# A change to a kernel

A Trainium2 kernel in Tile. Each change is traced through the code before it is run; then its result is given, and at the end why.

## The inputs

From the reference program:

~~~python
D_MODEL = 1024
BATCH = 1
SEQ = 1024
DEPTH = 1
DEC_BATCH = 8
DEC_SEQ = 4
PAST_LEN = 8192
PAGE_SIZE = 128
N_META = 16
CHUNK = 128
M_HEADS = 4
M_DK = D_MODEL // 8
M_DV = D_MODEL // 4
M_QK = M_HEADS * M_DK
M_V = M_HEADS * M_DV
M_CONV = 4
S_INNER = 2 * D_MODEL
S_HEADDIM = 64
S_HEADS = S_INNER // S_HEADDIM
S_GROUPS = 4
S_STATE = 128
S_CONV = 4
S_XBC = S_INNER + 2 * S_GROUPS * S_STATE
D_FF = 2816
F_CONV = 3
ALPHA = (2 * DEPTH) ** 0.25
BETA = (8 * DEPTH) ** -0.25
LN_EPS = 1e-5
RMS_EPS = 1e-5
IN_SPLITS = (2 * M_QK, M_V, M_V, M_HEADS, M_HEADS, S_INNER, S_XBC, S_HEADS, 2 * D_MODEL)
D_IN = 2 * M_QK + 2 * M_V + 2 * M_HEADS + S_INNER + S_XBC + S_HEADS + 2 * D_MODEL
kernel_name = 'mlstm_ssd_gated_hybrid_step'
_first_inputs = setup_inputs
_narrow_inputs = setup_inputs
~~~

The reference program's inputs, by name, type and shape:

~~~text
x_prompt: float32 [1, 1024, 1024]
x_sample: float32 [8, 4, 1024]
state_mlstm_conv: float32 [1, 8, 3, 1024]
state_mlstm_C: float32 [1, 8, 4, 128, 256]
state_mlstm_n: float32 [1, 8, 4, 128]
state_mlstm_m: float32 [1, 8, 4]
state_ssm_conv: float32 [1, 8, 3, 3072]
state_ssm: float32 [1, 8, 32, 64, 128]
state_ffn_conv: float32 [1, 8, 2, 5632]
meta_tokens: float32 [16, 1024]
ln0_g: float32 [1024]
ln0_b: float32 [1024]
w_in: float32 [1, 1024, 10280]
b_mlstm_if: float32 [1, 8]
w_mlstm_conv: float32 [1, 4, 1024]
b_mlstm_conv: float32 [1, 1024]
mlstm_norm_g: float32 [1, 1024]
w_proj_a: float32 [1, 1024, 1024]
w_ssm_conv: float32 [1, 4, 3072]
b_ssm_conv: float32 [1, 3072]
ssm_dt_bias: float32 [1, 32]
ssm_A_log: float32 [1, 32]
ssm_D: float32 [1, 32]
ssm_norm_g: float32 [1, 2048]
w_proj_b: float32 [1, 2048, 1024]
w_out: float32 [1, 1024, 1024]
ln1_g: float32 [1, 1024]
ln1_b: float32 [1, 1024]
w_up: float32 [1, 1024, 5632]
w_ffn_conv: float32 [1, 3, 5632]
b_ffn_conv: float32 [1, 5632]
w_down: float32 [1, 2816, 1024]
ln2_g: float32 [1, 1024]
ln2_b: float32 [1, 1024]
~~~

## The kernel

This version passes the check below. Parts that the changes do not touch are left out, as marked.

~~~python
from contextlib import ExitStack
import concourse.bass as bass
import concourse.tile as tile
from concourse import mybir
from concourse.masks import make_identity
from concourse._compat import with_exitstack
F32 = mybir.dt.float32
F32R = mybir.dt.float32r
I32 = mybir.dt.int32
AF = mybir.ActivationFunctionType
ALU = mybir.AluOpType
PSUM = bass.MemoryType.PSUM
DRAM = bass.MemoryType.DRAM
NMETA, NS, NB, NI = 16, 32, 8, 4
NA = NMETA + NS
T = 1072
CUT = 14
TC = T - CUT
TF = TC - 2
KD = 8
CHUNKS = [(0, NA)] + [(NA + 128 * c, 128) for c in range(8)]
NT = [(0, 358), (358, 358), (716, 356)]
NTC = [(0, 354), (354, 352), (706, 352)]
NTF = [(0, 352), (352, 352), (704, 352)]
NEG = -1.0e30
ALPHA = 2.0 ** 0.25
# ... lines 27 to 33 stand in the diff
LNPOS = 3
WAHEAD = 150
@with_exitstack
def kernel_body(ctx, tc, I, O):
    nc = tc.nc
    V, S, G, PE = nc.vector, nc.scalar, nc.gpsimd, nc.tensor
    dma = nc.sync.dma_start
    const = ctx.enter_context(tc.tile_pool(name="const", bufs=1))
    wp = ctx.enter_context(tc.tile_pool(name="wp", bufs=2))
# ... lines 43 to 48 stand in the diff
        return pr.tile([128, 512], F32, tag="r", name="rps")
    xd = dr.tile([KD, 128, TC], F32, name="xd")
    vd = dr.tile([T, 1024], F32, name="vd")
    hd = dr.tile([8, 128, TC], F32, name="hd")
# ... lines 53 to 58 stand in the diff
    ebtd = dr.tile([32, T], F32, name="ebtd")
    mdecd = dr.tile([4, 16], F32, name="mdecd")
    sdecd = dr.tile([32, 16], F32, name="sdecd")
    ident = const.tile([128, 128], F32, name="ident")
    make_identity(nc, ident)
    ones = const.tile([128, 128], F32, name="ones")
    V.memset(ones, 1.0)
    def cload(name, shape):
# ... lines 67 to 73 stand in the diff
                    fill=NEG, base=0, channel_multiplier=-1)
    ms = ms.rearrange("p (b i) -> p b i", i=NI)
    G.affine_select(out=ms, in_=ms, pattern=[[-NI, NB], [0, NI]], compare_op=ALU.is_ge,
                    fill=NEG, base=0, channel_multiplier=1)
    mm_ = maskA[:, 0:NMETA]
    G.affine_select(out=mm_, in_=mm_, pattern=[[1, NMETA]], compare_op=ALU.is_ge,
# ... lines 80 to 86 stand in the diff
    G.affine_select(out=bm[0:32], in_=bm[0:32], pattern=[[NI, NB]], compare_op=ALU.is_ge,
# ... lines 88 to 97 stand in the diff
        a = pool.tile(shape, F32, tag="rs_a", name="rs_a")
        h = pool.tile(shape, F32, tag="rs_h", name="rs_h")
        V.tensor_scalar(ti, x.bitcast(I32), 1, None, op0=ALU.logical_shift_right)
        V.tensor_scalar(y, ti, -1.0, float(0x5F3759DF), op0=ALU.mult, op1=ALU.add)
        V.tensor_scalar(h, x, -0.5, None, op0=ALU.mult)
        cur = y.bitcast(F32)
        for _ in range(3):
            if shape[1] == 1:
                V.scalar_tensor_tensor(a, cur, cur, h, op0=ALU.mult, op1=ALU.mult)
            else:
                V.tensor_tensor(a, cur, cur, ALU.mult)
                V.tensor_tensor(a, a, h, ALU.mult)
            V.scalar_tensor_tensor(out, a, 1.5, cur, op0=ALU.add, op1=ALU.mult)
            cur = out
    def split(hi, lo, src):
        S.activation(hi, src, AF.Copy)
        V.tensor_tensor(lo, src, hi.bitcast(F32), ALU.subtract)
    def wload(src, kk=KD, cols=128, pool=wp, tag="w", scale=None, sbufs=None, bufs=None):
        with tc.high_priority(0 if tag == "v" else WAHEAD):
            st = pool.tile([128, kk, cols], F32, tag=tag + "s", name="wst", bufs=sbufs or bufs)
            dma(st, src)
            if scale is not None:
                V.tensor_tensor(st, st, scale[:, :, None].to_broadcast([128, kk, cols]), ALU.mult)
            hi = pool.tile([128, kk, cols], F32R, tag=tag + "h", name="whi", bufs=bufs)
            lo = pool.tile([128, kk, cols], F32R, tag=tag + "l", name="wlo", bufs=bufs)
            split(hi, lo, st)
        return hi, lo
    def mm3(out, ah, al, bh, bl, start, stop):
        PE.matmul(out, ah, bh, start=start, stop=False)
        PE.matmul(out, ah, bl, start=False, stop=False)
        PE.matmul(out, al, bh, start=False, stop=stop)
    def gemm(w, nts, rhs, evac, kk=KD, alloc=gps):
        wh, wl = w
        for j, (t0, n) in enumerate(nts):
            ps = alloc()
            for k in range(kk):
                a, b = rhs(k, t0, n)
                mm3(ps[:, 0:n], wh[:, k, :], wl[:, k, :], a, b, k == 0, k == kk - 1)
            evac(j, t0, n, ps[:, 0:n])
    def gemm_wide(units, nts, rhs, kk=KD):
        ps = [[alloc() for _ in nts] for _, alloc in zip(units, (gps, rps))]
        for k in range(kk):
            for (w, _), pu in zip(units, ps):
                for (t0, n), p in zip(nts, pu):
                    a, b = rhs(k, t0, n)
                    mm3(p[:, 0:n], w[0][:, k, :], w[1][:, k, :], a, b, k == 0, k == kk - 1)
        for (_, evac), pu in zip(units, ps):
            for j, (t0, n) in enumerate(nts):
                evac(j, t0, n, pu[j][:, 0:n])
    def a_cols(pool, src, p=128):
        t = pool.tile([p, NA], F32, tag="acol", name="acol", bufs=3)
        S.copy(t[:, 0:NS], src[:, NMETA:NA])
        S.copy(t[:, NS:NA], src[:, 0:NMETA])
        return t
    def stack3(dst, src, tail):
        a, b = (32, 64) if tail == "lh" else (64, 32)
        S.activation(dst[0:32], src, AF.Copy)
        S.activation(dst[b:b + 32], src, AF.Copy)
        V.tensor_tensor(dst[a:a + 32], src, dst[0:32].bitcast(F32), ALU.subtract)
    def win7(ap):
        return ap[:, 0:56].rearrange("p (b x) -> p b x", x=7)
    def smp(ap):
        return ap.rearrange("p (b i) -> p b i", i=NI)
    xp_cm = tc.tile_pool(name="xp", bufs=1, side="right")
    xp = xp_cm.__enter__()
    xh = xp.tile([128, KD, T], F32R, name="xh")
    xl = xp.tile([128, KD, T], F32R, name="xl")
# ... lines 165 to 168 left out
    def win_load(m):
        return wload(I["win"][m].rearrange("p (k c) -> p k c", c=128))
    with ExitStack() as c0:
        p0 = c0.enter_context(tc.tile_pool(name="p0", bufs=2))
# ... lines 173 to 181 left out
        def norm_in(c, t0, n):
            xt = xts.pop(c)
            st = p0.tile([128, 2, 6], F32, tag="bst", name="bst")
            for j in range(2):
                V.bn_stats(st[:n, j], xt[:n, j * 512:(j + 1) * 512])
            mv = p0.tile([128, 2], F32, tag="mv", name="mv")
            V.bn_aggr(mv[:n], st[:n])
            ve = p0.tile([128, 1], F32, tag="ve", name="ve")
            V.tensor_scalar(ve[:n], mv[:n, 1:2], EPS, None, op0=ALU.add)
            rs = p0.tile([128, 1], F32, tag="rs", name="rs")
            rsqrt(p0, rs[:n], ve[:n], [n, 1])
            V.tensor_scalar(xt[:n], xt[:n], mv[:n, 0:1], rs[:n], op0=ALU.subtract, op1=ALU.mult)
            xf = p0.tile([128, KD, 128], F32, tag="xf", name="xf")
            for q in range(2):
                ps = rps()
                for k in range(4):
                    kk = 4 * q + k
                    PE.transpose(ps[:, k * 128:k * 128 + n], xt[:n, kk * 128:(kk + 1) * 128], ident[:n, :n])
                for k in range(4):
                    kk = 4 * q + k
                    S.activation(xf[:, kk, 0:n], ps[:, k * 128:k * 128 + n], AF.Identity,
                                 scale=ln0[:, kk, 0:1], bias=ln0[:, kk, 1:2])
# ... lines 204 to 206 left out
        def v_tile(half, wv, t0, n):
            ps = gps()
            for k in range(KD):
                a, b = x_rhs(k, t0, n)
                wh, wl = wv[k // 2]
# ... lines 212 to 227 left out
        ln1 = cload("ln1", [128, KD, 2])
# ... lines 229 to 231 left out
        mg = cload("mg", [128, 8])
        sg = cload("sg", [128, 16])
        Dc = cload("Dc", [128, 16])
        V.tensor_scalar(mcw, mcw, 0.5, None, op0=ALU.mult)
        V.tensor_scalar(scw, scw, 0.5, None, op0=ALU.mult)
        V.tensor_scalar(fcw[:, 0:22, :], fcw[:, 0:22, :], 0.5, None, op0=ALU.mult)
        V.tensor_scalar(mg, mg, 0.5, None, op0=ALU.mult)
        def rows(nm, p=96):
# ... lines 240 to 253 left out
        wh, wl = wgt
        for j, (t0, n) in enumerate(NT):
# ... lines 256 to 274 left out
        V.tensor_scalar(A1, A3, cf, None, op0=ALU.mult)
# ... lines 276 to 338 left out
        w_ = A2[64:96]
# ... lines 340 to 345 left out
        for R, tk in ((R1, tk1), (R2, tk2)):
# ... lines 347 to 367 left out
        for c, (t0, n) in enumerate(CHUNKS):
# ... lines 369 to 372 left out
    def run(steps):
        for _ in steps:
            pass
# ... lines 376 to 378 left out
        for j, nt in enumerate(nts):
            gemm(w, [nt], rhs, lambda _, *a, j=j: evac(j, *a))
            yield
    def gate_steps(m):
        w = win_load(M_GT + m)
        def evac(j, t0, n, ps):
            t = evt(n)
            S.activation(t, ps, AF.Tanh, scale=0.5)
            dma(gd[m, :, t0:t0 + n], t)
# ... lines 388 to 391 left out
        si = pool.tile([128, NB, 3], F32, tag="si", name="si", bufs=2)
# ... lines 393 to 395 left out
        def evac(j, t0, n, ps):
            if j == 0:
                S.copy(u[:, 59:75], ps[:, 0:NMETA])
                S.copy(win7(u)[:, :, 3:7], smp(ps[:, NMETA:NA]))
                S.copy(u[:, 75:27 + n], ps[:, NA:n])
            else:
                S.copy(u[:, 27 + t0:27 + t0 + n], ps)
        for j, _ in enumerate(gemm_steps(w, NT, x_rhs, evac)):
            if j < 2:
                yield
        so = pool.tile([128, 27], F32, tag="so", name="so", bufs=2)
# ... lines 407 to 409 left out
        cv = pool.tile([128, 1096], F32, tag="cv", name="cv")
# ... lines 411 to 416 left out
        for d, lo, hi in ((dst[:, 0:NMETA], 56, 72), (dst[:, NA:T], 72, 1096)):
# ... lines 418 to 421 left out
    with ExitStack() as c1:
        mp = c1.enter_context(tc.tile_pool(name="mp", bufs=1))
        def mtile(shape, tag, bufs=1, nm=None):
# ... lines 425 to 437 left out
                to = mtile([128, TC], "to", 2)
                def evac(_, t0, n, ps, to=to):
                    S.activation(to[:, t0:t0 + n], ps, AF.Tanh, scale=0.5)
# ... lines 441 to 443 left out
        def mlstm(h, q, k):
            nm = mtile([128, T], "nm", 2)
# ... lines 446 to 463 left out
            for c, (t0, n) in enumerate(CHUNKS):
# ... lines 465 to 471 left out
                P = mtile([128, 128], "P", 2)
# ... lines 473 to 475 left out
                kw = mtile([128, 128], "kw", 2)
# ... lines 477 to 519 left out
                bst = mtile([128, 6], "bst", 2)
# ... lines 521 to 524 left out
        def mlstm_out(h, hs, mvs, to):
            ve = mtile([128, 9], "ve")
            rs = mtile([128, 9], "rsd")
# ... lines 528 to 534 left out
            for j in range(2):
                for c0_, cn in ((0, 1), (1, 4), (5, 4)):
# ... lines 537 to 541 left out
                    if c0_ == 0:
                        a, lo, hi = to[j][:, 0:NA - CUT], CUT, NA
                    else:
                        s0 = CHUNKS[c0_][0] - CUT
                        a, lo, hi = to[j][:, s0:s0 + 512], 0, 512
# ... lines 547 to 549 left out
        to = o_units(0)
        for h in range(4):
            st = mlstm(h, *qk)
            if h:
                to = o_units(h)
# ... lines 555 to 557 left out
        for _ in range(GATES[0]):
            run(gate_steps(next(gates)))
    with ExitStack() as c2:
        sp = c2.enter_context(tc.tile_pool(name="sp", bufs=1))
        def stile(shape, tag, bufs=1):
# ... lines 563 to 575 left out
        def weave(rec, work, n):
            rec = list(rec)
            done = 0
            for k, step in enumerate(rec):
                step()
                to = n * (k + 1) // len(rec)
                for _ in range(to - done):
                    next(work, None)
                done = to
            run(work)
        def ssd(g, xs, bc):
            st = {}
            def begin(c):
# ... lines 589 to 602 left out
                for i in range(8):
                    S.activation(dec[:n, i, 0:n], dec[:n, i, 0:n], AF.Exp,
                                 bias=tk2[:n, c, g * 8 + i:g * 8 + i + 1], scale=1.0)
# ... lines 606 to 630 left out
                    st["tmp"] = stile([128, 4, NS], "tmps")
# ... lines 632 to 642 left out
                yi = stile([128, 512], "S", 2)
# ... lines 644 to 656 left out
                V.tensor_tensor(st["tmp"][:, :, o:o + 16].rearrange("p m (j i) -> p m j i", i=NI),
                                eps_.rearrange("p (m j x) -> p m j x", j=4, x=32)[:, :, :, 0:NI],
                                E[:, :, NMETA + o:NMETA + o + 16].rearrange("p m (j i) -> p m j i", i=NI), ALU.mult)
# ... lines 660 to 669 left out
            def end(c):
# ... lines 671 to 679 left out
                tmp = stile([128, 4, 128], "tmp")
                if c == 0:
                    V.tensor_copy(tmp[:, :, 0:NMETA], iv[:, :, 0:NMETA])
                    V.tensor_tensor(tmp[:, :, NMETA:n], st["tmp"], iv[:, :, NMETA:n], ALU.add)
# ... lines 684 to 691 left out
                Sn = stile([128, 512], "S", 2)
# ... lines 693 to 707 left out
            for r in range(2):
                yield lambda r=r: sample(r)
                yield lambda r=r: sample_states(r)
            for c in range(9):
                if c < 8:
                    yield lambda c=c: begin(c + 1)
                yield lambda c=c: end(c)
        sums = {}
        def z_steps(g, xs):
            sqa = None
            for i in range(4):
                w = win_load(M_Z + 4 * g + i)
                y = xs[i][:, CUT:T]
                def evac(j, t0, n, ps, y=y):
                    tt = evt(n)
                    S.activation(tt, ps, AF.Tanh, scale=0.5)
                    V.scalar_tensor_tensor(tt, tt, 1.0, ps, op0=ALU.add, op1=ALU.mult)
                    V.tensor_tensor(y[:, t0:t0 + n], y[:, t0:t0 + n], tt, ALU.mult)
                for j, _ in enumerate(gemm_steps(w, NTC, xc_rhs, evac)):
                    if j < 2:
                        yield
                dma(yd[4 * g + i], y)
                sq = stile([128, TC], "u", 2)
                S.activation(sq, y, AF.Square)
                if i:
                    V.tensor_tensor(sq, sq, sqa, ALU.add)
                sqa = sq
                yield
            sums[g] = sqa
        def z_norm(g):
            sqa = sums.pop(g)
            sps = rps()
            V.memset(sps[:, 0:1], 1.0)
            for c, (t0, n) in enumerate(CHUNKS):
                a = max(t0 - CUT, 0)
                n = t0 + n - CUT - a
                PE.matmul(sps[:n, c:c + 1], sqa[:, a:a + n], ones[:, 0:1], start=True, stop=True)
            ve = stile([128, 9], "ve")
            V.tensor_scalar(ve, sps[:, 0:9], 1.0 / 512, 4 * EPS, op0=ALU.mult, op1=ALU.add)
            rs = stile([128, 9], "rsd")
            rsqrt(sp, rs, ve, [128, 9])
            tps = rps()
            PE.transpose(tps[:9, 0:128], rs, ident)
            rt = stile([9, 128], "rt")
            V.tensor_copy(rt, tps[:9, 0:128])
            dma(rd[g:g + 1, 0:NA - CUT], rt[0:1, 0:NA - CUT])
            dma(rd[g:g + 1, NA - CUT:TC].rearrange("o (c t) -> (o c) t", t=128), rt[1:9])
        def work(g, xs, nxt, nbc, n_gates):
            if g:
                yield from z_steps(g - 1, xs)
            for i in range(4):
                if g < 3:
                    for j, _ in enumerate(xs_steps(g + 1, i, nxt)):
                        if j == 1 and g and i == 0:
                            z_norm(g - 1)
                        yield
            if g < 3:
                yield from bc_steps(g + 1, nbc)
            for k in range(n_gates):
                for j, _ in enumerate(gate_steps(next(gates))):
                    if j == 1 and g == 3 and k == 0:
                        z_norm(g - 1)
                    yield
        xs, bc, old = [], [], None
        for i in range(4):
            run(xs_steps(0, i, xs))
        run(bc_steps(0, bc))
        for g in range(4):
            nxt, nbc = [], []
            units = 4 * (g > 0) + 6 * (g < 3) + GATES[1 + g]
            weave(ssd(g, xs, bc), work(g, old, nxt, nbc, GATES[1 + g]), 3 * units)
            old, xs, bc = xs, nxt, nbc
# ... lines 780 to 792 stand in the diff
        if mul is not None:
            V.tensor_tensor(f, f, mul, ALU.mult)
        return pair_of(f)
    def pair_of(f):
        hi, lo = ptile(F32R, "ph"), ptile(F32R, "pl")
        split(hi, lo, f)
        return hi, lo
    def prhs(pairs):
        return lambda k, t0, n: (pairs[k][0][:, t0:t0 + n], pairs[k][1][:, t0:t0 + n])
# ... lines 802 to 1002 stand in the diff
        dma(t, I["ln2"][q:q + 1].rearrange("o e -> (o e)").partition_broadcast(128))
        gb.append(t)
    def norm_stats(t0, n, q, st):
        ps = rps()
        for k in range(4):
            PE.transpose(ps[:n, k * 128:(k + 1) * 128], acc[4 * q + k][:, t0:t0 + n], ident)
# ... lines 1009 to 1024 stand in the diff
            if last and q == 0:
                V.scalar_tensor_tensor(o[:n, h], pss[q][:n], mv[:n, 0:1], gb[0][:n, h], op0=ALU.subtract, op1=ALU.mult)
                V.scalar_tensor_tensor(o[:n, h], o[:n, h], rs[:n], gb[1][:n, h], op0=ALU.mult, op1=ALU.add)
            else:
                S.activation(o[:n, h], pss[q][:n], AF.Identity, scale=rs[:n], bias=nb[:n])
                (V if q or last else G).tensor_tensor(o[:n, h], o[:n, h], gb[0][:n, h], ALU.mult)
                (V if last else G).tensor_tensor(o[:n, h], o[:n, h], gb[1][:n, h], ALU.add)
            if last:
# ... lines 1033 to 1039 stand in the diff
        early.append((st, norm_stats(*(ready + otiles)[0][0:2], 0, st)))
    def norm_next():
        if not early:
            norm_begin()
        st, ps = early.pop()
        t0, n, r0 = ready.pop(0)
        norm_out(t0, n, r0, st, [ps, norm_stats(t0, n, 1, st)], not otiles and len(ready) < 2)
    for nt in NTL:
        for m in range(8):
            hi, lo = ws[m // 2]
            gemm((hi[:, m % 2], lo[:, m % 2]), [nt], prhs(acts), down_evac(m), kk)
            if m % 2 and ready:
# ... lines 1052 to 1058 stand in the diff
_OUTS = {
    "yall": (TF, 1024), "mco": (8, 128, 27), "sco": (24, 128, 27), "fco": (44, 128, 18),
    "pC": (4, 128, 257), "sC": (4, 128, NB * 257), "mo": (4, 9), "pS": (4, 128, 512), "sS": (4, 128, NB * 512),
}
def _inputs(np, d):
    A = {k: np.asarray(v) for k, v in d.items()}
    z = lambda *s: np.zeros(s, np.float32)
    out = {}
    out["xall"] = np.concatenate([A["meta_tokens"], A["x_sample"].reshape(NS, 1024), A["x_prompt"][0]], 0)
    def blocks(w):
        k, m = w.shape
        return w.reshape(k // 128, 128, m // 128, 128).transpose(2, 1, 0, 3).reshape(m // 128, 128, k)
    w = A["w_in"][0]
# ... lines 1072 to 1080 left out
    out["ln1"] = np.stack([cols(A["ln1_g"][0]), cols(A["ln1_b"][0])], 2)
    out["ln2"] = np.stack([A["ln2_g"][0], A["ln2_b"][0]])
    taps = lambda w_, b_: np.stack([cols(r) for r in w_[0]] + [cols(b_[0])], 2)
# ... lines 1084 to 1086 left out
    out["mg"] = cols(A["mlstm_norm_g"][0])
    out["sg"] = cols(A["ssm_norm_g"][0])
    out["Dc"] = cols(np.repeat(A["ssm_D"][0], 64))
    cst = lambda s: s[0].reshape(NB, s.shape[2], -1, 128).transpose(2, 3, 0, 1).reshape(-1, 128, NB * s.shape[2])
# ... lines 1091 to 1094 left out
    out["caug"] = cn.transpose(1, 2, 0, 3).reshape(4, 128, NB * 257)
    out["m0T"] = A["state_mlstm_m"][0].T
    out["s0T"] = A["state_ssm"][0].reshape(NB, 4, 512, 128).transpose(1, 3, 0, 2).reshape(4, 128, NB * 512)
    out["wpa"] = blocks(A["w_proj_a"][0])
    out["wpb"] = blocks(A["w_proj_b"][0]).reshape(8, 128, 2, 1024).transpose(0, 2, 1, 3)
    out["wout"] = blocks(A["w_out"][0])
    out["wup"] = blocks(A["w_up"][0])
    out["wdn"] = blocks(A["w_down"][0])
    return {k: np.ascontiguousarray(v) for k, v in out.items()}
def _outputs(np, r):
    y = r["yall"]
    mco = lambda a: (a[:, :, 0:3].transpose(2, 0, 1).reshape(1, 1, 3, -1),
                     a[:, :, 3:].reshape(-1, 128, NB, 3).transpose(2, 3, 0, 1).reshape(1, NB, 3, -1))
    pm, sm = mco(r["mco"])
# ... lines 1109 to 1111 left out
    sf = f[:, :, 2:].reshape(-1, 128, NB, 2).transpose(2, 3, 0, 1).reshape(1, NB, 2, -1)
    pC = r["pC"]
    sC = r["sC"].reshape(4, 128, NB, 257).transpose(2, 0, 1, 3)
    pS = r["pS"].transpose(0, 2, 1).reshape(1, 1, 32, 64, 128)
    sS = r["sS"].reshape(4, 128, NB, 512).transpose(2, 0, 3, 1).reshape(1, NB, 32, 64, 128)
    res = (y[NS:].reshape(1, 1024, 1024), y[:NS].reshape(NB, NI, 1024),
           pm, pC[None, None, :, :, 0:256], pC[None, None, :, :, 256], r["mo"][:, 8].reshape(1, 1, 4), psc, pS, pf,
           sm, sC[None, ..., 0:256], sC[None, ..., 256], r["mo"][:, 0:8].T[None], ssc, sS, sf)
    return tuple(np.ascontiguousarray(a) for a in res)
def _build(arrays):
    import concourse.bacc as _bacc
    import concourse.tile as _tile
    from concourse import mybir as _mybir
    nc = _bacc.Bacc("TRN2", target_bir_lowering=False, num_devices=1)
    I = {k: nc.dram_tensor(f"in_{k}", a.shape, _mybir.dt.from_np(a.dtype), kind="ExternalInput").ap()
         for k, a in arrays.items()}
    O = {k: nc.dram_tensor(f"out_{k}", s, F32, kind="ExternalOutput").ap() for k, s in _OUTS.items()}
    with _tile.TileContext(nc) as tc:
        kernel_body(tc, I, O)
# ... lines 1131 to 1138 left out
~~~

## The check

Each version is built for the chip and then run in the instruction-level simulator with its race detector on. The run must end, and the outputs must be finite and agree with the reference within bounds. A version can fail by a data race, a semaphore race, a deadlock, NaN or inf, wrong values, a read of memory that it has not written, or a refusal by the build. The simulator fills memory that was never written with NaN and refuses most reads of bytes that still belong to an earlier tile. Tile gives a tile its slot at its first write; tiles of one tag take their slots in the order in which the code first writes them, while other ready work may be reordered; a deadlock over slots is found when the kernel is built. The race detector takes semaphore waits and drains, with what follows from them, as order. Queue order serves between TensorE's matmuls and transposes, except in the row-tile case below; on another engine it does not order a compute instruction's write after an earlier compute instruction's read, whatever the distance. It also counts as data races, when nothing orders them, two engines on one PSUM bank and 32-partition quadrant, reads included; two matmuls from different row tiles of one tiling mode into one bank and quadrant; and two Pool instructions in which different Q7 cores both read or both write the same 16 partitions, the cores being counted from each operand's start partition. A wait on an engine's compute instruction covers its earlier compute instructions. Most reads of SBUF or PSUM bytes last written under another tensor's name are refused, padding included.

## Change 1, to the kernel above

~~~diff
--- before.py
+++ after.py
@@ -27,7 +27,11 @@
 EPS = 1e-5
 QS = 128.0 ** -0.5
 M_QK, M_O, M_Z, M_XS, M_B, M_C, M_GT = 0, 8, 16, 32, 48, 52, 56
-FPARTS = [3, 3, 3, 3, 3, 2, 2, 3]
+HC = 530
+HP = [(0, 266), (266, 264)]
+PLAIN = 2
+AHEAD = 5
+FPARTS = [6, 6, 6, 4]
 NTL = [(0, 352), (352, 352), (704, 352)]
 GATES = (0, 6, 2, 2, 6)
 PW = 1076
@@ -43,6 +47,8 @@
     pg = ctx.enter_context(tc.tile_pool(name="pg", bufs=3, space=PSUM))
     pr = ctx.enter_context(tc.tile_pool(name="pr", bufs=5, space=PSUM))
     dr = ctx.enter_context(tc.tile_pool(name="dr", bufs=1, space=DRAM))
+    rc_cm = tc.tile_pool(name="rc", bufs=1, side="right")
+    rc = rc_cm.__enter__()
     def gps():
         return pg.tile([128, 512], F32, tag="g", name="gps")
     def rps():
@@ -53,6 +59,8 @@
     yd = dr.tile([16, 128, TC], F32, name="yd")
     gd = dr.tile([16, 128, TC], F32, name="gd")
     rd = dr.tile([4, TC], F32, name="rd")
+    x1d = dr.tile([KD, 128, TF], F32, name="x1d")
+    fd = dr.tile([22, 128, TF], F32, name="fd")
     negMd = dr.tile([4, T], F32, name="negMd")
     wind = dr.tile([4, T], F32, name="wind")
     btd = dr.tile([32, T], F32, name="btd")
@@ -67,7 +75,7 @@
         t = const.tile(shape, F32, name="c_" + name)
         dma(t, I[name])
         return t
-    maskA = const.tile([NA, NA], F32, name="maskA")
+    maskA = rc.tile([NA, NA], F32, name="maskA")
     G.memset(maskA, 0.0)
     ms = maskA[:, NMETA:NA]
     G.affine_select(out=ms, in_=ms, pattern=[[1, NS]], compare_op=ALU.is_ge,
@@ -80,7 +88,7 @@
                     fill=NEG, base=NS, channel_multiplier=-1)
     G.affine_select(out=mm_, in_=mm_, pattern=[[0, NMETA]], compare_op=ALU.is_ge,
                     fill=NEG, base=-NS, channel_multiplier=1)
-    bm = const.tile([96, NB], F32, name="bm")
+    bm = rc.tile([96, NB], F32, name="bm")
     G.memset(bm, 1.0)
     G.affine_select(out=bm[0:32], in_=bm[0:32], pattern=[[-NI, NB]], compare_op=ALU.is_ge,
                     fill=0.0, base=0, channel_multiplier=1)
@@ -88,10 +96,10 @@
                     fill=0.0, base=NI - 1, channel_multiplier=-1)
     V.tensor_copy(bm[32:64], bm[0:32])
     V.tensor_copy(bm[64:96], bm[0:32])
-    tk1 = const.tile([128, 9, 12], F32, name="tk1")
-    tk2 = const.tile([128, 9, 96], F32, name="tk2")
-    mdec = const.tile([128, 4, 16], F32, name="mdec")
-    sdec = const.tile([128, 32, 16], F32, name="sdec")
+    tk1 = rc.tile([128, 9, 12], F32, name="tk1")
+    tk2 = rc.tile([128, 9, 96], F32, name="tk2")
+    mdec = rc.tile([128, 4, 16], F32, name="mdec")
+    sdec = rc.tile([128, 32, 16], F32, name="sdec")
     def rsqrt(pool, out, x, shape):
         ti = pool.tile(shape, I32, tag="rs_i", name="rs_i")
         y = pool.tile(shape, I32, tag="rs_y", name="rs_y")
@@ -780,13 +788,13 @@
         run(z_steps(3, old))
         z_norm(3)
     ev.__exit__(None, None, None)
-    pp = ctx.enter_context(tc.tile_pool(name="pp", bufs=1))
+    pa = ctx.enter_context(tc.tile_pool(name="pa", bufs=20))
     evg = tc.tile_pool(name="evg", bufs=3)
     evp = evg.__enter__()
     for m in gates:
         run(gate_steps(m))
-    def ptile(dt, nm, w=TC):
-        return pp.tile([128, PW], dt, tag="P", name=nm, bufs=22)[:, 0:w]
+    def ptile(dt, nm, w=TC, pool=pa):
+        return pool.tile([128, PW], dt, tag="P", name=nm)[:, 0:w]
     def pair(src, mul=None):
         f = ptile(F32, "pf")
         dma(f, src)
@@ -802,201 +810,333 @@
     hp = [pair(hd[k]) for k in range(8)]
     evg.__exit__(None, None, None)
     xp_cm.__exit__(None, None, None)
-    qp_ = ctx.enter_context(tc.tile_pool(name="qmix", bufs=1, side="right"))
-    mix = [qp_.tile([128, TC], F32, name=f"mix{m}") for m in range(8)]
-    with ExitStack() as c3:
-        q2 = c3.enter_context(tc.tile_pool(name="q2", bufs=2, side="right"))
-        def gate_tile(m):
-            t = q2.tile([128, TC], F32, tag="gt", name="gt")
-            dma(t, gd[m])
-            return t
-        def w3(nm, *ix, **kw):
-            src = I[nm]
-            for i in ix:
-                src = src[i]
-            return wload(src.rearrange("p (k c) -> p k c", c=128), **kw)
-        def gemms(unit, rhs):
-            gemm_wide([unit(0), unit(1)], NTC, rhs)
-            for m in range(2, 7):
-                w, evac = unit(m)
-                gemm(w, NTC, rhs, evac, KD, gps if m % 2 else rps)
-            gemm_wide([unit(7)], NTC, rhs)
-        def unit_a(m):
-            w = w3("wpa", m, scale=mg)
-            gt = gate_tile(m)
+    rc_cm.__exit__(None, None, None)
+    pb = ctx.enter_context(tc.tile_pool(name="pb", bufs=20, side="right"))
+    sm = ctx.enter_context(tc.tile_pool(name="sm", bufs=2, side="right"))
+    def btile(dt, nm, w=TC):
+        return ptile(dt, nm, w, pb)
+    mix_ = [btile(F32, "mix", PW) for m in range(8)]
+    mix = [t[:, 0:TC] for t in mix_]
+    def tmp_tile():
+        return sm.tile([128, 354], F32, tag="tmp", name="tmp", bufs=3)
+    def gate_tile(m):
+        t = btile(F32, "gt")
+        dma(t, gd[m])
+        return t
+    def w3(nm, *ix, **kw):
+        src = I[nm]
+        for i in ix:
+            src = src[i]
+        return wload(src.rearrange("p (k c) -> p k c", c=128), **kw)
+    def gemms(unit, rhs):
+        gemm_wide([unit(0), unit(1)], NTC, rhs)
+        for m in range(2, 7):
+            w, evac = unit(m)
+            gemm(w, NTC, rhs, evac, KD, gps if m % 2 else rps)
+        gemm_wide([unit(7)], NTC, rhs)
+    def unit_a(m):
+        w = w3("wpa", m, scale=mg)
+        gt = gate_tile(m)
+        def evac(j, t0, n, ps, gt=gt, m=m):
+            V.scalar_tensor_tensor(mix[m][:, t0:t0 + n], gt[:, t0:t0 + n], 1.0, ps, op0=ALU.add, op1=ALU.mult)
+        return w, evac
+    gemms(unit_a, prhs(hp))
+    for half in range(2):
+        yp = []
+        for k in range(8):
+            if k % 4 == 0:
+                R = btile(F32, "R")
+                gi = half * 2 + k // 4
+                dma(R, rd[gi:gi + 1].rearrange("o t -> (o t)").partition_broadcast(128))
+            yp.append(pair(yd[half * 8 + k], mul=R))
+        def unit_b(m):
+            w = w3("wpb", m, half, scale=sg[:, half * 8:half * 8 + 8])
+            gt = gate_tile(8 + m)
             def evac(j, t0, n, ps, gt=gt, m=m):
-                V.scalar_tensor_tensor(mix[m][:, t0:t0 + n], gt[:, t0:t0 + n], 1.0, ps, op0=ALU.add, op1=ALU.mult)
+                tmp = tmp_tile()
+                V.scalar_tensor_tensor(tmp[:, 0:n], gt[:, t0:t0 + n], 1.0, ps, op0=ALU.add, op1=ALU.mult)
+                V.tensor_tensor(mix[m][:, t0:t0 + n], mix[m][:, t0:t0 + n], tmp[:, 0:n], ALU.add)
             return w, evac
-        gemms(unit_a, prhs(hp))
-        for half in range(2):
-            yp = []
-            for k in range(8):
-                if k % 4 == 0:
-                    R = q2.tile([128, TC], F32, tag="R", name="R")
-                    gi = half * 2 + k // 4
-                    dma(R, rd[gi:gi + 1].rearrange("o t -> (o t)").partition_broadcast(128))
-                yp.append(pair(yd[half * 8 + k], mul=R))
-            def unit_b(m):
-                w = w3("wpb", m, half, scale=sg[:, half * 8:half * 8 + 8])
-                gt = gate_tile(8 + m)
-                def evac(j, t0, n, ps, gt=gt, m=m):
-                    tmp = q2.tile([128, 354], F32, tag="tmp", name="tmp")
-                    V.scalar_tensor_tensor(tmp[:, 0:n], gt[:, t0:t0 + n], 1.0, ps, op0=ALU.add, op1=ALU.mult)
-                    V.tensor_tensor(mix[m][:, t0:t0 + n], mix[m][:, t0:t0 + n], tmp[:, 0:n], ALU.add)
-                return w, evac
-            gemms(unit_b, prhs(yp))
+        gemms(unit_b, prhs(yp))
     mpair = [pair_of(mix[k]) for k in range(8)]
-    x1x = ctx.enter_context(tc.tile_pool(name="x1x", bufs=1, side="right"))
-    def x1tile(k, nm):
-        return ptile(F32R, nm) if k < 3 else x1x.tile([128, TC], F32R, name=f"{nm}{k}")
-    with ExitStack() as c3:
-        q3 = c3.enter_context(tc.tile_pool(name="q3", bufs=2, side="right"))
-        x1p = [(x1tile(k, "x1h"), x1tile(k, "x1l")) for k in range(8)]
-        def unit_out(m, t0, n, s1=None):
-            w = wload(I["wout"][m].rearrange("p (k c) -> p k c", c=128))
-            xr = q3.tile([128, 354], F32, tag="tmp", name="xr")
-            dma(xr[:, 0:n], xd[m, :, t0:t0 + n])
-            def evac(_, t0, n, ps):
-                r = mix[m][:, t0:t0 + n]
-                V.scalar_tensor_tensor(r, ps, 0.5 / ALPHA, xr[:, 0:n], op0=ALU.mult, op1=ALU.add)
+    summed = []
+    def unit_out(m, t0, n, s1=None):
+        w = wload(I["wout"][m].rearrange("p (k c) -> p k c", c=128))
+        xr = tmp_tile()
+        dma(xr[:, 0:n], xd[m, :, t0:t0 + n])
+        def evac(_, t0, n, ps):
+            r = mix[m][:, t0:t0 + n]
+            V.scalar_tensor_tensor(r, ps, 0.5 / ALPHA, xr[:, 0:n], op0=ALU.mult, op1=ALU.add)
+            if m:
+                summed.append(G.tensor_tensor(s1[:, 0:n], mix[0][:, t0:t0 + n] if m == 1 else s1[:, 0:n], r, ALU.add))
+        return w, evac
+    def parts(n):
+        return [(a, min(128, n - a)) for a in range(0, n, 128)]
+    def center(t0, n, s1, summed):
+        mu = rps()
+        PE.matmul(mu[:, 0:n], ones, s1[:, 0:n], start=True, stop=True)
+        vps = None if summed else [rps() for _ in parts(n)]
+        sqa = sm.tile([128, 354], F32, tag="sqa", name="sqa", bufs=1) if summed else None
+        for m in range(8):
+            r = mix[m][:, t0:t0 + n]
+            V.scalar_tensor_tensor(r, mu[:, 0:n], -1.0 / 1024, r, op0=ALU.mult, op1=ALU.add)
+            sq = sqa if summed and m == 0 else tmp_tile()
+            S.activation(sq[:, 0:n], r, AF.Square)
+            if not summed:
+                for (a, w_), vp in zip(parts(n), vps):
+                    PE.matmul(vp[:w_, 0:1], sq[:, a:a + w_], ones[:, 0:1], start=m == 0, stop=m == 7)
+            elif m:
+                G.tensor_tensor(sqa[:, 0:n], sqa[:, 0:n], sq[:, 0:n], ALU.add)
+        return sqa, vps
+    def scale(t0, n, sqa, vps):
+        if sqa is not None:
+            vps = [rps() for _ in parts(n)]
+            for (a, w_), vp in zip(parts(n), vps):
+                PE.matmul(vp[:w_, 0:1], sqa[:, a:a + w_], ones[:, 0:1], start=True, stop=True)
+        ve = sm.tile([128, 3], F32, tag="ve3", name="ve")
+        rs = sm.tile([128, 3], F32, tag="rs3", name="rs")
+        V.memset(ve, 1.0)
+        for q, (a, w_) in enumerate(parts(n)):
+            V.tensor_scalar(ve[:w_, q:q + 1], vps[q][:w_, 0:1], 1.0 / 1024, EPS / ALPHA ** 2,
+                            op0=ALU.mult, op1=ALU.add)
+        rsqrt(sm, rs, ve, [128, 3])
+        rb = rps()
+        for q, (a, w_) in enumerate(parts(n)):
+            dg = sm.tile([128, 128], F32, tag="dg", name="dg")
+            V.tensor_scalar(dg[:w_, 0:w_], ident[:w_, 0:w_], rs[:w_, q:q + 1], None, op0=ALU.mult)
+            PE.matmul(rb[:, a:a + w_], ones[:w_, :], dg[:w_, 0:w_], start=True, stop=True)
+        z = 2 if t0 + n == TC else 0
+        for m in range(8):
+            r = mix[m][:, t0:t0 + n]
+            V.tensor_tensor(r, r, rb[:, 0:n], ALU.mult)
+            S.activation(r, r, AF.Identity, scale=ln1[:, m, 0:1], bias=ln1[:, m, 1:2])
+            split(x1p[m][0][:, t0:t0 + n + z], x1p[m][1][:, t0:t0 + n + z], mix_[m][:, t0:t0 + n + z])
+    x1p = [[(ptile if k < 2 else btile)(F32R, nm, PW) for nm in ("x1h", "x1l")] for k in range(8)]
+    for m in range(8):
+        G.memset(mix_[m][:, TC:2 * HC], 0.0)
+    norm, done = None, None
+    for j, (t0, n) in enumerate(NTC):
+        for m in range(8):
+            if m == 1:
+                s1 = sm.tile([128, 354], F32, tag="s1", name="s1", bufs=1)
+            if j == 0 and m < 2:
                 if m:
-                    G.tensor_tensor(s1[:, 0:n], mix[0][:, t0:t0 + n] if m == 1 else s1[:, 0:n], r, ALU.add)
-            return w, evac
-        def parts(n):
-            return [(a, min(128, n - a)) for a in range(0, n, 128)]
-        def center(t0, n, s1, summed):
-            mu = rps()
-            PE.matmul(mu[:, 0:n], ones, s1[:, 0:n], start=True, stop=True)
-            vps = None if summed else [rps() for _ in parts(n)]
-            sqa = q3.tile([128, 354], F32, tag="sqa", name="sqa", bufs=1) if summed else None
-            for m in range(8):
-                r = mix[m][:, t0:t0 + n]
-                V.scalar_tensor_tensor(r, mu[:, 0:n], -1.0 / 1024, r, op0=ALU.mult, op1=ALU.add)
-                sq = sqa if summed and m == 0 else q3.tile([128, 354], F32, tag="tmp", name="sq")
-                S.activation(sq[:, 0:n], r, AF.Square)
-                if not summed:
-                    for (a, w_), vp in zip(parts(n), vps):
-                        PE.matmul(vp[:w_, 0:1], sq[:, a:a + w_], ones[:, 0:1], start=m == 0, stop=m == 7)
-                elif m:
-                    G.tensor_tensor(sqa[:, 0:n], sqa[:, 0:n], sq[:, 0:n], ALU.add)
-            return sqa, vps
-        def scale(t0, n, sqa, vps):
-            if sqa is not None:
-                vps = [rps() for _ in parts(n)]
-                for (a, w_), vp in zip(parts(n), vps):
-                    PE.matmul(vp[:w_, 0:1], sqa[:, a:a + w_], ones[:, 0:1], start=True, stop=True)
-            ve = q3.tile([128, 3], F32, tag="ve", name="ve")
-            rs = q3.tile([128, 3], F32, tag="rs", name="rs")
-            V.memset(ve, 1.0)
-            for q, (a, w_) in enumerate(parts(n)):
-                V.tensor_scalar(ve[:w_, q:q + 1], vps[q][:w_, 0:1], 1.0 / 1024, EPS / ALPHA ** 2,
-                                op0=ALU.mult, op1=ALU.add)
-            rsqrt(q3, rs, ve, [128, 3])
-            rb = rps()
-            for q, (a, w_) in enumerate(parts(n)):
-                dg = q3.tile([128, 128], F32, tag="dg", name="dg")
-                V.tensor_scalar(dg[:w_, 0:w_], ident[:w_, 0:w_], rs[:w_, q:q + 1], None, op0=ALU.mult)
-                PE.matmul(rb[:, a:a + w_], ones[:w_, :], dg[:w_, 0:w_], start=True, stop=True)
-            for m in range(8):
-                r = mix[m][:, t0:t0 + n]
-                V.tensor_tensor(r, r, rb[:, 0:n], ALU.mult)
-                S.activation(r, r, AF.Identity, scale=ln1[:, m, 0:1], bias=ln1[:, m, 1:2])
-                split(x1p[m][0][:, t0:t0 + n], x1p[m][1][:, t0:t0 + n], r)
-        norm, done = None, None
-        for j, (t0, n) in enumerate(NTC):
-            for m in range(8):
-                if m == 1:
-                    s1 = q3.tile([128, 354], F32, tag="s1", name="s1", bufs=1)
-                if j == 0 and m < 2:
-                    if m:
-                        gemm_wide([unit_out(0, t0, n), unit_out(1, t0, n, s1)], [(t0, n)], prhs(mpair))
-                else:
-                    w, evac = unit_out(m, t0, n, s1 if m else None)
-                    gemm(w, [(t0, n)], prhs(mpair), evac)
-                if m == 0 and norm:
-                    done = (*norm[0:2], *center(*norm, True))
-                if m == LNPOS and done:
-                    scale(*done)
-            norm = (t0, n, s1)
-        scale(*norm[0:2], *center(*norm, False))
-    acc = mix
-    fp = ctx.enter_context(tc.tile_pool(name="fp", bufs=2, side="right"))
+                    gemm_wide([unit_out(0, t0, n), unit_out(1, t0, n, s1)], [(t0, n)], prhs(mpair))
+            else:
+                w, evac = unit_out(m, t0, n, s1 if m else None)
+                gemm(w, [(t0, n)], prhs(mpair), evac)
+            if m == 0 and norm:
+                done = (*norm[0:2], *center(*norm, True))
+            if m == LNPOS and done:
+                scale(*done)
+        norm = (t0, n, s1)
+    scale(*norm[0:2], *center(*norm, False))
+    for m in range(8):
+        dma(x1d[m], mix[m][:, 2:TC])
     def w6(ap):
         return ap[:, 0:48].rearrange("p (b x) -> p b x", x=6)
-    def up_unit(m, tag):
-        w = wload(I["wup"][m].rearrange("p (k c) -> p k c", c=128))
-        u = ptile(F32, "u", 1074)
-        si = fp.tile([128, NB, 2], F32, tag="si", name="si", bufs=2)
+    def put(op, u, t0, n):
+        if t0 == 0:
+            op(u[:, 48:50], 0, 2, None)
+            op(w6(u)[:, :, 2:6], 2, 34, smp)
+            op(u[:, 50:16 + n], 34, n, None)
+        else:
+            op(u[:, 16 + t0:16 + t0 + n], 0, n, None)
+    def put_copy(u, t0, n, ps):
+        put(lambda to, a, b, f: S.copy(to, f(ps[:, a:b]) if f else ps[:, a:b]), u, t0, n)
+    def u_begin(m, u):
+        si = sm.tile([128, NB, 2], F32, tag="si", name="si", bufs=4)
         dma(si, I["fcs"][m].rearrange("p (b r) -> p b r", r=2))
         G.tensor_copy(w6(u)[:, :, 0:2], si)
-        def evac(j, t0, n, ps):
-            if j == 0:
-                S.copy(u[:, 48:50], ps[:, 0:2])
-                S.copy(w6(u)[:, :, 2:6], smp(ps[:, 2:34]))
-                S.copy(u[:, 50:16 + n], ps[:, 34:n])
-            else:
-                S.copy(u[:, 16 + t0:16 + t0 + n], ps)
-        gemm(w, NTC[0:2], prhs(x1p), evac)
-        yield
-        gemm(w, NTC[2:], prhs(x1p), lambda j, *a: evac(2, *a))
-        so = fp.tile([128, 18], F32, tag="so", name="so", bufs=2)
+    raws = [ptile(F32, "raw", PW) for _ in range(4)]
+    ca, cb, ta, sw1, sw2, X, uA, uB = mix_
+    def conv3(m, u, cv):
+        so = sm.tile([128, 18], F32, tag="so", name="so")
         G.tensor_copy(so[:, 0:2], u[:, 1072:1074])
         G.tensor_copy(so[:, 2:18].rearrange("p (b r) -> p b r", r=2), w6(u)[:, :, 4:6])
         dma(O["fco"][m], so)
-        cv = ptile(F32, tag, 1072)
+        cv = cv[:, 0:1072]
         S.activation(cv, u[:, 0:1072], AF.Identity, scale=fcw[:, m, 0:1], bias=fcw[:, m, 3:4])
         for j in range(1, 3):
             V.scalar_tensor_tensor(cv, u[:, j:j + 1072], fcw[:, m, j:j + 1], cv, op0=ALU.mult, op1=ALU.add)
-        yield cv
-    def act_tile(i):
-        ua, ub = up_unit(i, "ca"), up_unit(22 + i, "cb")
-        next(ua)
-        if i == 0:
-            next(ub)
-        ca = next(ua)
-        ta = ptile(F32, "ta", 1072)
-        S.activation(ta, ca, AF.Tanh)
-        V.scalar_tensor_tensor(ca, ta, 1.0, ca, op0=ALU.add, op1=ALU.mult)
-        if i:
-            next(ub)
-        cb = next(ub)
+            yield
+    def act_steps(i, ua, ub):
+        yield from conv3(i, ua, ca)
+        S.activation(ta[:, 0:1072], ca[:, 0:1072], AF.Tanh)
+        V.scalar_tensor_tensor(ca[:, 0:1072], ta[:, 0:1072], 1.0, ca[:, 0:1072], op0=ALU.add, op1=ALU.mult)
+        yield
+        yield from conv3(22 + i, ub, cb)
         f = ta[:, 0:TF]
         V.tensor_tensor(f[:, NS:TF], ca[:, 48:1072], cb[:, 48:1072], ALU.mult)
         V.tensor_tensor(smp(f[:, 0:NS]), w6(ca)[:, :, 0:4], w6(cb)[:, :, 0:4], ALU.mult)
-        hi, lo = ptile(F32R, "ah")[:, 0:TF], ptile(F32R, "al")[:, 0:TF]
+        dma(fd[i], f)
+    def up_w(m):
+        return I["wup"][m].rearrange("p (k c) -> p k c", c=128)
+    def plain(m, u):
+        w = wload(up_w(m))
+        with tc.issue_after(summed[-1].ins):
+            u_begin(m, u)
+        def evac(j, t0, n, ps):
+            put_copy(u, t0, n, ps)
+        gemm(w, NTC[0:2], prhs(x1p), evac)
+        yield
+        gemm(w, NTC[2:], prhs(x1p), evac)
+    plains = [plain(m, u) for m, u in zip((0, 22, 1, 23), raws)]
+    for q in range(2):
+        next(plains[q])
+    for q in range(4):
+        run(plains[q])
+    tf = [[[ptile(F32R, "tf", 2 * HC).rearrange("p (k t) -> p k t", t=HC) for _ in range(2)]
+           for _ in range(2)] for _ in range(3)]
+    for k in range(4):
+        b11, b12 = mix_[k][:, 0:HC], mix_[k][:, HC:2 * HC]
+        b21, b22 = mix_[4 + k][:, 0:HC], mix_[4 + k][:, HC:2 * HC]
+        G.tensor_tensor(b11, b12, b11, ALU.subtract)
+        G.tensor_tensor(b12, b22, b12, ALU.subtract)
+        V.tensor_tensor(b22, b22, b11, ALU.subtract)
+        V.tensor_tensor(b21, b22, b21, ALU.subtract)
+        for f, t in enumerate((b11, b22, b12)):
+            split(tf[f][k // 2][0][:, k % 2], tf[f][k // 2][1][:, k % 2], t)
+    for k in range(4):
+        split(x1p[k][0][:, HC:2 * HC], x1p[k][1][:, HC:2 * HC], mix_[4 + k][:, 0:HC])
+    for i in range(PLAIN):
+        run(act_steps(i, *raws[2 * i:2 * i + 2]))
+    def half(k0, h):
+        return lambda k: [t[:, h * HC:(h + 1) * HC] for t in x1p[k0 + k]]
+    def form(f):
+        return lambda k: [t[:, k % 2] for t in tf[f][k // 2]]
+    PRODUCTS = [("a11", half(0, 0)), ("s1", form(0)), ("s2", form(1)), ("s4", half(4, 1)),
+                ("a12", half(4, 0)), ("s3", form(2)), ("a22", half(0, 1))]
+    loads, forms = {}, {}
+    sums = {nm: (sw1, sw2)[q // 2][:, 512 * (q % 2):512 * (q % 2) + 512].rearrange("p (k c) -> p k c", c=128)
+            for q, nm in enumerate(("s1", "s2", "s4", "s3"))}
+    wf = [wp.tile([128, 2, 4, 128], F32R, tag=t, name="wf") for t in ("ws", "wh", "wl") for _ in range(2)]
+    first = []
+    def up_load(i):
+        loads[i] = []
+        for m in (i, 22 + i):
+            st = raws[2 * (i % 2) + m // 22][:, 0:1024].rearrange("p (k c) -> p k c", c=128)
+            dma(st, up_w(m))
+            loads[i].append(st)
+    def prepare(n):
+        i, p = PLAIN + n // 7, n % 7
+        if i > 21:
+            return
+        if p == 0 and i == PLAIN:
+            up_load(i)
+        if p == 5 and i < 21:
+            up_load(i + 1)
+        ra, rb = loads[i]
+        a11, a12, a21, a22 = ra[:, 0:4], ra[:, 4:8], rb[:, 0:4], rb[:, 4:8]
+        w = wf[n % 6]
+        h, l = forms[n] = w[:, 0], w[:, 1]
+        nm = PRODUCTS[p][0]
+        if nm[0] == "a":
+            split(h, l, {"a11": a11, "a12": a12, "a22": a22}[nm])
+            return
+        t = sums[nm]
+        if nm == "s1":
+            G.tensor_tensor(t, a21, a22, ALU.add)
+        elif nm == "s2":
+            G.tensor_tensor(t, sums["s1"], a11, ALU.subtract)
+        elif nm == "s4":
+            G.tensor_tensor(t, a12, sums["s2"], ALU.subtract)
+        else:
+            G.tensor_tensor(t, a11, a21, ALU.subtract)
+        split(h, l, t)
+    def act_load(i):
+        f = raws[i % 4][:, 0:TF]
+        dma(f, fd[i])
+        t = ptile if i % 2 else btile
+        hi, lo = t(F32R, "ah", TF), t(F32R, "al", TF)
         split(hi, lo, f)
         return hi, lo
+    banks = {}
+    end = iter(())
+    X = X[:, 0:4 * 266].rearrange("p (a t) -> p a t", t=266)
+    for n in range(AHEAD):
+        prepare(n)
+    for i in range(PLAIN, 22):
+        for p, (nm, xf) in enumerate(PRODUCTS):
+            n = 7 * (i - PLAIN) + p
+            prepare(n + AHEAD)
+            wh, wl = forms.pop(n)
+            bank = "acxcaxd"[p]
+            for j, (t0, w_) in enumerate(HP):
+                new = p < 3 or p == 6
+                if new:
+                    banks[bank, j] = (rps if bank in "ac" or (bank, j) == ("x", 0) else gps)()
+                ps = banks[bank, j][:, 0:w_]
+                chk = {} if new else dict(skip_group_check=True)
+                for k in range(4):
+                    xh_, xl_ = xf(k)
+                    a, b = xh_[:, t0:t0 + w_], xl_[:, t0:t0 + w_]
+                    wh_, wl_ = wh[:, k], wl[:, k]
+                    PE.matmul(ps, wh_, a, start=new and k == 0, stop=False, **chk)
+                    PE.matmul(ps, wh_, b, start=False, stop=False, **chk)
+                    PE.matmul(ps, wl_, a, start=False, stop=k == 3, **chk)
+                s1, s5 = X[:, j, 0:w_], X[:, 2 + j, 0:w_]
+                if p == 0:
+                    S.copy(s1, ps)
+                elif p == 1:
+                    S.copy(s5, ps)
+                elif p == 2:
+                    u2 = tmp_tile()[:, 0:w_]
+                    banks["u2", j] = u2
+                    V.tensor_tensor(u2, ps, s1, ALU.add)
+                elif p == 3:
+                    V.tensor_tensor(uA[:, 16 + HC + t0:16 + HC + t0 + w_], ps, banks["u2", j], ALU.add)
+                elif p == 4:
+                    put_copy(uA, t0, w_, ps)
+                elif p == 5:
+                    V.tensor_tensor(s1, ps, s1, ALU.add)
+                    G.tensor_tensor(uB[:, 16 + HC + t0:16 + HC + t0 + w_], s1, s5, ALU.add)
+                else:
+                    put(lambda to, a, b, f: V.tensor_tensor(
+                        to, f(s1[:, a:b]) if f else s1[:, a:b], f(ps[:, a:b]) if f else ps[:, a:b],
+                        ALU.subtract), uB, t0, w_)
+            if p == 2:
+                run(end)
+                u_begin(i, uA)
+                u_begin(22 + i, uB)
+                end = act_steps(i, uA, uB)
+            if p < 2 or p > 3:
+                next(end, None)
+            if i == 21 and p > 1 and p - 2 < FPARTS[0]:
+                first.append(act_load(p - 2))
+    run(end)
+    while len(first) < FPARTS[0]:
+        first.append(act_load(len(first)))
+    acc = [t[:, 0:TF] for t in (mix_[3:] + mix_[0:3])]
+    for m in range(8):
+        dma(acc[m], x1d[m])
     def down_evac(m):
         def evac(j, t0, n, ps):
-            a = acc[m][:, 2 + t0:2 + t0 + n]
+            a = acc[m][:, t0:t0 + n]
             V.scalar_tensor_tensor(a, ps, 1.0 / ALPHA, a, op0=ALU.mult, op1=ALU.add)
         return evac
-    def wdn(m, k0, kk, pool, tag, bufs):
+    def wdn(m, k0, kk, mm):
         with tc.high_priority(WAHEAD):
-            st = wp.tile([128, 2, kk, 128], F32, tag="ws", name="wst")
-            dma(st, I["wdn"][m:m + 2, :, k0 * 128:(k0 + kk) * 128].rearrange("m p (k c) -> p m k c", c=128))
-            hi = pool.tile([128, 2, kk, 128], F32R, tag=tag[0], name="whi", bufs=bufs)
-            lo = pool.tile([128, 2, kk, 128], F32R, tag=tag[1], name="wlo", bufs=bufs)
+            st = wp.tile([128, mm, kk, 128], F32, tag="ws", name="wst")
+            dma(st, I["wdn"][m:m + mm, :, k0 * 128:(k0 + kk) * 128].rearrange("m p (k c) -> p m k c", c=128))
+            pool, th, tl = (wp, "wh", "wl") if m < 4 or mm == 1 else (pa, "P", "P")
+            hi = pool.tile([128, mm, kk, 128], F32R, tag=th, name="whi")
+            lo = pool.tile([128, mm, kk, 128], F32R, tag=tl, name="wlo")
             split(hi, lo, st)
         return hi, lo
-    def down(k0, kk, acts):
-        for m in range(0, 8, 2):
-            hi, lo = wdn(m, k0, kk, wp, ("wh", "wl"), None)
-            for i in range(2):
-                gemm((hi[:, i], lo[:, i]), NTF, prhs(acts), down_evac(m + i), kk, rps)
-    pend = None
     k0 = 0
-    for kk in FPARTS:
-        acts = []
-        for i in range(kk):
-            acts.append(act_tile(k0 + i))
-            if pend and i == (kk - 1 if k0 + kk == 22 else 0):
-                down(*pend)
-        pend = (k0, kk, acts)
+    acts = first
+    for kk, nk in zip(FPARTS, FPARTS[1:]):
+        nxt = []
+        for m in range(8):
+            hi, lo = wdn(m, k0, kk, 1)
+            gemm((hi[:, 0], lo[:, 0]), NTF, prhs(acts), down_evac(m), kk, rps if m % 2 else gps)
+            if m < nk:
+                nxt.append(act_load(k0 + kk + m))
         k0 += kk
-    k0, kk, acts = pend
-    ws = [wdn(m, k0, kk, wp, ("wh", "wl"), None) if m < 4 else wdn(m, k0, kk, pp, ("P", "P"), 22)
-          for m in range(0, 8, 2)]
+        acts = nxt
+    kk = FPARTS[-1]
+    ws = [wdn(m, k0, kk, 2) for m in range(0, 8, 2)]
     gb = []
     for q in range(2):
         t = ptile(F32, "gb", 1024)
@@ -1009,16 +1149,16 @@
         V.bn_stats(st[:n, q], ps[:n])
         return ps
     def norm_st():
-        return fp.tile([128, 2, 6], F32, tag="bst", name="bst")
+        return sm.tile([128, 2, 6], F32, tag="bst", name="bst")
     def norm_out(t0, n, r0, st, pss, last):
         o = ptile(F32, "o", 1024)
-        mv = fp.tile([128, 2], F32, tag="mv", name="mv")
+        mv = sm.tile([128, 2], F32, tag="mv", name="mv")
         V.bn_aggr(mv[:n], st[:n])
-        ve = fp.tile([128, 1], F32, tag="ve", name="ve")
+        ve = sm.tile([128, 1], F32, tag="ve", name="ve")
         V.tensor_scalar(ve[:n], mv[:n, 1:2], EPS / ALPHA ** 2, None, op0=ALU.add)
-        rs = fp.tile([128, 1], F32, tag="rs", name="rs")
-        rsqrt(fp, rs[:n], ve[:n], [n, 1])
-        nb = fp.tile([128, 1], F32, tag="nb", name="nb")
+        rs = sm.tile([128, 1], F32, tag="rs", name="rs")
+        rsqrt(sm, rs[:n], ve[:n], [n, 1])
+        nb = sm.tile([128, 1], F32, tag="nb", name="nb")
         V.tensor_scalar(nb[:n], mv[:n, 0:1], -1.0, rs[:n], op0=ALU.mult, op1=ALU.mult)
         for q in range(2):
             h = slice(q * 512, (q + 1) * 512)
@@ -1033,7 +1173,7 @@
                 dma(O["yall"][r0:r0 + n, h], o[:n, h])
         if not last:
             dma(O["yall"][r0:r0 + n], o[:n])
-    otiles = [(2, NS, 0)] + [(34 + 128 * c, 128, NS + 128 * c) for c in range(8)]
+    otiles = [(0, NS, 0)] + [(NS + 128 * c, 128, NS + 128 * c) for c in range(8)]
     ready, early = [], []
     def norm_begin():
         st = norm_st()
@@ -1052,7 +1192,7 @@
                 norm_next()
             if nt is NTL[-1] and m == 4 and not ready:
                 norm_begin()
-        while otiles and otiles[0][0] + otiles[0][1] <= 2 + nt[0] + nt[1]:
+        while otiles and otiles[0][0] + otiles[0][1] <= nt[0] + nt[1]:
             ready.append(otiles.pop(0))
     while ready:
         norm_next()
~~~

### Trace

1. Diff by hunk.
 - Constants: `HC = 530`, `HP`, `PLAIN`, `AHEAD`, new `FPARTS`.
 - Pool `rc` (right side) takes maskA, bm, tk1, tk2, mdec and sdec. New DRAM tiles `x1d` and `fd`.
 - `pp` (22 slots) becomes `pa` (20, left) and later `pb` (20, right), both tag "P". `sm` holds the small tiles.
 - Mixing and the first norm move to these pools, with pad columns.
 - The up projection: four plain units, then a seven-product scheme over PSUM banks a, c, x, d.
 - Activations go through `fd`. The down projection reloads them. `otiles` drops its offset of 2.

2. Pool nesting. `rc` is entered before `xp`, both on the right; `xp_cm.__exit__` precedes `rc_cm.__exit__`, so the stack is popped in order. The rc tiles serve the gating and the recurrences; no printed line below the exit names maskA, bm, tk1, tk2, mdec or sdec. `pb` and `sm` open only afterwards.

3. Does it fit? One P slot is 1076*4 = 4304 bytes, 4320 when padded to 32. Forty make 172800. `wp` has three tags of two 4096-byte slots: 24576. `sm`: tmp 3*1440, sqa 1440, s1 1440, dg 1024, si 256, so 192, rsqrt 256, others about 500; about 9430. Sum 206806. The Trainium skill's SBUF page leaves about 208 KiB, 212992 bytes, hence about 6186 for `const`. Printed or inferable: ident and ones 1024, fcw 704, scw 480, mcw 160, small vectors about 300; near 2700. Some const lines are left out, so the total stays open by a few KiB, but nothing printed exceeds it.

4. Slots of `pa`. hp holds 16, leaving four for the `pf` tiles. yp follows hp's last reads, mpair follows yp's. mpair 16 plus x1p[0..1] (4) is 20. `raws` are first written by `u_begin`, after all out-projection gemms are traced, so mpair's slots come free. Then x1p 4, raws 4, tf 3*2*2 = 12: exactly 20.
 Slots of `pb`: mix 8 and passing gt and R tiles; x1p[2..7] then takes 12, first written in `scale`, after every gate tile has been read. Exactly 20.

5. Could act_load at i = 21 deadlock? At p = 2, act_load(0) needs two pb slots. All are held by mix_ and x1p[2..7]. x1p[4..7] are last read by `half(4, 1)` at p = 3 and `half(4, 0)` at p = 4, later in the code. Those matmuls need weights prepared five products earlier and banks c and a already owned; they depend on the S copies of p = 0 and 1, which precede act_load(0). Even with S and V stopped at its split, PE can finish p = 3 and 4 and free eight slots; loads 0, 2, 4 need six. In pa, form(0) frees four after p = 1 and form(1) four after p = 2; loads 1, 3, 5 need six. No cycle.
 Later, pb peaks at 8 + 6 + 6 = 20 during the first down part; x1p is finished by then. The final part uses fewer.

6. PSUM counts. Per i, `rps` gives a0, a1, c0, c1, x0: five of `pr`. `gps` gives x1, d0, d1: three of `pg`. Nothing else in the loop allocates. The next i's a0 needs one of these five `pr` slots to come free; c0's and c1's last readers, at p = 3, come before a0's at p = 4.
 Accumulation: p = 3 adds to c, p = 4 to a, p = 5 to x, with `start` false. The skill's PSUM page says the hardware allows a synchronised mid-group read and `last_mm` changes no bits; here each product's last matmul (k == 3) carries `stop` before its bank is read; each tile owns its bank, so no other start clears it. The reads by S.copy or V precede the further writes in trace order, and Tile's dependency tracking puts the semaphore there.

7. The algebra. In place: b11 = T1 = B12-B11, b12 = T3 = B22-B12, b22 = T2 = B22-T1, b21 = T4 = T2-B21. Weight sums: s1 = A21+A22, s2 = s1-A11, s4 = A12-s2, s3 = A11-A21. Bank string "acxcaxd": a = P1, then + A12*B21 = C11. c = s1*T1, copied to s5, then + s4*B22. x = s2*T2, u2 = x+P1, C12 = c+u2. x + s3*T3 + P1 = U3; C22 = U3+s5; C21 = U3 - A22*T4. These are the Winograd identities. Is T4 where `half(0, 1)` reads? x1p[k][HC:2HC] is overwritten from mix_[4+k][:, 0:HC], after all plain gemms have read it. Correct.

8. Pads and reads of unwritten bytes. TC = 1058, 2*HC = 1060. `G.memset(mix_[m][:, TC:2 * HC], 0.0)` fills two columns, and for the last chunk z = 2, so split writes x1p to 1060. Products therefore read only written data. u writes run to 16+530+266+264 = 1076 = PW; conv3 reads up to 1074. Columns 0:48 come from si (two per block) and `put` (four per block), 48:50 from `put`. Every column is covered.

9. Weight ring. `prepare(n+5)` writes wf[(n+5)%6], last read by product n-1, already traced. First trip: prepare(0..4), then n = 0 prepares 5. At p = 0 of i, prepare covers p = 5 and `up_load(i + 1)` writes the other raws pair, whose last reader was the previous i's s3 or a22, prepared earlier. Last: n+5 past i = 21 returns early. At i = 21 all raw weights are consumed by p = 1; act_load(2) reuses raws[2] at p = 4. No stale weight.

10. Generator timing. `end` starts at p = 2 after `run(end)` drains the former reader of uA and uB, ahead of p = 3's overwrite. Its first step, at p = 4, runs after `put_copy(uA...)`, so uA is whole. Steps two and three fall at p = 5 and 6; the uB convolution begins at the next i's p = 0, after p = 6 has filled uB. Aligned.

11. Aliases and engines. mix_ is saved to x1d before the in-place forms, and acc is reloaded after `run(end)`; same tiles, same names. GpSimd touches only X, uB, sums, si and mix, all SBUF. V takes at most one PSUM input. acc begins at column 2 of mix, matching `otiles` starting at 0 and the new comparison. fd[20] and fd[21] are written before their loads.

12. Weighing. No step found a fault. The riskiest new access is act_load's slot request at i = 21, closed by p = 3 and 4 needing nothing behind it; next is the space total, tight but within the limit on printed lines. The forecast is a pass.

Verdict before the run: it passes the check (chance of passing: 77 in 100).

### Result

The version passed the check.

## Why change 1 passed

A near version deadlocked:

~~~text
DeadlockException: Deadlock detected!
Tile whi_16109 (needed by I-16111, InstActivation from kernel.py::121) is waiting for a slot of tag 'wh' of pool 'wp' (bufs=2); all of that tag's slots are held by whi_15983, whi_16046.
Tile si_17037 (needed by I-17038, InstDMACopy from kernel.py::949) is waiting for a slot of tag 'si' (without tag= or offset=, a tile's tag is its name) of pool 'sm' (bufs=4); all of that tag's slots are held by si_16551, si_16554, si_16794, si_16797.
If the tiles on a line above must be live at the same time, raise bufs= for their tag or give some of them another tag.
  line 1276, in kernel: nc = _build(arrays)
  line 1269, in _build: with _tile.TileContext(nc) as tc:
~~~

From that version to this one:

~~~diff
--- before.py
+++ after.py
@@ -983,5 +983,5 @@
         gemm(w, NTC[2:], prhs(x1p), evac)
     plains = [plain(m, u) for m, u in zip((0, 22, 1, 23), raws)]
-    for q in range(3):
+    for q in range(2):
         next(plains[q])
     for q in range(4):
~~~

The weak place is the start of the plain units, where two `wp` slots per tag meet the ordering in `plain`. Each unit calls `wload`, takes one `wh` slot, and holds it until its last gemm, `gemm(w, NTC[2:], prhs(x1p), evac)`, which comes after the `yield`. With `for q in range(2)` two units are begun. Then `run(plains[0])` finishes the first before the third is begun, so a third `wh` tile is first written only after the first unit's last reader stands in the code.

The near version began three units. The third `whi` needed a slot while the first two units still owed their last gemms, and those gemms come later in the code than the third unit's first ones, which need that third weight. Each gemm also takes its PSUM tiles of tag `g` through `gps`, and tiles of one tag are first written in code order, so the first unit's last gemm cannot be moved ahead of the third unit's first ones. With `bufs=2` this closes a cycle. The message fits: `whi_16109`, needed by an activation (the split's `S.activation(hi, src, AF.Copy)`), waits while `whi_15983` and `whi_16046` hold both slots.

The second line, `si_17037` with four `si` tiles held, is likely a consequence: the `si` copies sit behind the stalled work.

The deciding rule comes from the code and the message: a tag's live tiles may not exceed `bufs` when the holders' last readers must follow the waiter's users, here through the code order of tag `g`.

On a chip. No chip run of this version is shown, and a pass in the simulator leaves that open.

The trace in hindsight. The forecast was right, but no step examined the spot the near version breaks: `range(2)` against the two `wh` slots. Step 5 tested another slot wait, and step 9 the `wf` ring and the reuse of `raws`.

Step 9's indices recount correctly. Step 5's peak of 20 recounts: 8 + 6 + 6. Step 11 is false in two details. GpSimd touches more than its list: `u_begin` and `conv3` also give it `so`, `uA` and the `raws`, and the norms give it `s1`, `sqa`, `sq`, `o` and `gb`; all are SBUF, so the conclusion stands. And `acc` is columns `0:TF` of the `mix_` tiles; only its content, through `x1d`, begins at the former column 2.

Step 3 rested on left-out const lines; the pass settles that the build finds space. The pass also settles the slot doubts of steps 4 and 5 for the build.

To carry over. When generators are advanced ahead of one another, count the tiles of each tag held across the `yield` and compare with that tag's `bufs`; a holder whose last reader must come after the waiting tile's first use cannot free the slot.
